# A change to a kernel

A Trainium2 kernel in Tile for eight cores. Each change is traced through the code before it is run; then its result is given, and at the end why.

## The inputs

From the reference program:

~~~python
D_MODEL = 1024
BATCH = 1
SEQ = 512
DEPTH = 1
GRID_W = 64
CTX_LEN = 256
EPS = 1e-6
N_MOD = 6
MLA_V = 128
MLA_HEADS = D_MODEL // MLA_V
MLA_NOPE = 128
MLA_ROPE = 64
MLA_QK = MLA_NOPE + MLA_ROPE
MLA_Q_RANK = 3 * D_MODEL // 4
MLA_KV_RANK = D_MODEL // 4
MLA_WIDTH = MLA_HEADS * MLA_V
ROPE_BASE = 10000.0
Q_BLOCK = 128
HG_DK = 128
HG_HEADS = D_MODEL // HG_DK
HG_DV = D_MODEL // HG_HEADS
HG_FDIM = HG_HEADS * HG_DK
HG_WIDTH = HG_HEADS * HG_DV
HG_CHUNK = 64
N_EXPERTS = 32
TOP_K = 4
D_EXPERT = D_MODEL
SWIGLU_LIMIT = 7.0
SWIGLU_ALPHA = 1.702
MOE_BLOCK = 128
IN_SPLITS = (MLA_Q_RANK, MLA_KV_RANK + MLA_ROPE, HG_FDIM, HG_FDIM, HG_FDIM, HG_WIDTH, HG_WIDTH, D_MODEL, D_MODEL)
D_IN = MLA_Q_RANK + MLA_KV_RANK + MLA_ROPE + 3 * HG_FDIM + 2 * HG_WIDTH + 2 * D_MODEL
kernel_name = 'hybrid_mla_hgrn2_moe_diffusion_block'
~~~

## The kernel

This version passes the check below. Parts that the changes do not touch are left out, as marked.

~~~python
import numpy as np
import concourse.bass as bass
from concourse import mybir
F32 = mybir.dt.float32
F16 = mybir.dt.float16
BF = mybir.dt.bfloat16
AF = mybir.ActivationFunctionType
ALU = mybir.AluOpType
AX = mybir.AxisListType
GROUPS = [list(range(8))]
EPS = 1e-6
NB = 2
NA = 8 // NB
CAP = 104
LN_EXP = "natural_log_exp_and_others"
def input_shard_spec():
    e = ("core_a", "core_b", "hbm")
    return {
        "x": (None, e, None),
        "ctx": (None, e, None),
        "c": (None, e),
        "c_ctx": (e,),
# ... lines 23 to 30 left out
def _consts():
    inv = 10000.0 ** (-np.arange(16, dtype=np.float64) / 16)
    t = np.arange(512)
    ang = np.concatenate([(t // 64)[:, None] * inv, (t % 64)[:, None] * inv], -1)
    cos, sin = np.cos(ang), np.sin(ang)
    qtab = np.concatenate([cos, cos, -sin, sin], -1).T.astype(np.float32)
    own = np.zeros((8, 96, 128), np.float32)
    for r in range(8):
        own[r, :64, :32] = cos[r * 64 : r * 64 + 64]
        own[r, :64, 32:64] = cos[r * 64 : r * 64 + 64]
        own[r, :64, 64:96] = -sin[r * 64 : r * 64 + 64]
        own[r, :64, 96:] = sin[r * 64 : r * 64 + 64]
        own[r, 64:, :64] = 1.0
    mask = np.zeros((2, 6, 32, 32), np.float32)
    for li, m in enumerate([16, 8, 4, 2, 1]):
        for s in range(32):
            for u in range(32):
                if s // (2 * m) == u // (2 * m):
                    if s % (2 * m) < m <= u % (2 * m):
                        mask[0, li, s, u] = 1
                    if u % (2 * m) < m <= s % (2 * m):
                        mask[1, li, s, u] = 1
    mask[:, 5] = np.eye(32)
    mask = np.tile(mask.transpose(2, 0, 1, 3), (4, 1, 1, 1)).reshape(128, 2 * 6 * 32)
    misc = np.zeros((128, 384), np.float32)
    misc[:, 0:128] = np.eye(128)
    misc[:, 128:256] = np.triu(np.ones((128, 128)), 1)
    misc[:, 256:384] = np.arange(1, 129)[None, :]
    s = np.arange(128)[:, None]
    t = np.arange(128)[None, :]
    dec = np.zeros((16, 128, 128), np.float32)
    dec[0] = s > t
    dec[1] = s <= t
    dec[2] = s >= t
    dec[3] = s < t
    for i, m in enumerate([64, 32, 16, 8, 4, 2]):
        b = t // (2 * m) * (2 * m)
        left = t - b < m
        dec[4 + 2 * i] = np.where(left, (s > t) & (s < b + m), (s >= b + m) & (s <= t))
        dec[5 + 2 * i] = np.where(left, (s >= t) & (s < b + m), (s >= b + m) & (s < t))
    dec = dec.transpose(1, 0, 2).reshape(128, 16 * 128)
    return [a.astype(np.float16) for a in (qtab, mask, misc, dec)] + [own.reshape(768, 128)]
def kernel(tc, ins, outs):
    nc = tc.nc
    pid = nc.partition_id()
    names = ("qtab", "mask", "misc", "dec", "own")
    consts = {n: nc.inline_tensor(a, name="c_" + n) for n, a in zip(names, _consts())}
    with nc.allow_non_contiguous_dma(reason="small strided loads"):
        _body(tc, nc, ins, outs[0], pid, consts)
def _body(tc, nc, ins, out, pid, consts):
    pe, ve, sc, gp, sy = nc.tensor, nc.vector, nc.scalar, nc.gpsimd, nc.sync
    P = tc.alloc_tile_pool(name="persist", bufs=1, side="left")
    X0 = tc.alloc_tile_pool(name="early", bufs=1, side="left")
    MA = tc.alloc_tile_pool(name="mixa", bufs=1, side="left")
    MB = tc.alloc_tile_pool(name="mixb", bufs=1, side="right")
    PS = tc.alloc_tile_pool(name="ps", bufs=2, space=bass.MemoryType.PSUM)
    def ps(tag="ps", bufs=2, dt=F32):
        return PS.tile([128, 512 if dt == F32 else 1024], dt, tag=tag, bufs=bufs, name=tag)
    def psD():
        return ps("pD", 2)
    def psA(dt=F32):
        return ps("pA", 3, dt)
    def bc(ap, shape):
        return ap.broadcast_to(shape)
    sync_dep = mybir.DependencyInfo(mybir.DependencyClass.Sync, mybir.DependencyReason.DATA)
    def gate(dma, after):
        tc.add_manual_dep(dma.ins, after.ins.name, sync_dep, reason="load order")
    stage_c = P.tile([128, 2], BF, name="stage_c")
    sc.dma_start(out=stage_c[:, 0:1], in_=ins["c"].rearrange("o p -> p o"))
    sc.dma_start(out=stage_c[:, 1:2], in_=ins["c_ctx"].rearrange("(p o) -> p o", o=1))
    x_own = X0.tile([96, 1024], BF, name="x_own")
    sy.dma_start(out=x_own[0:64, :], in_=ins["x"][0, :, :])
    sy.dma_start(out=x_own[64:96, :], in_=ins["ctx"][0, :, :])
    wmA = X0.tile([128, 2048], BF, name="wmA")
    sy.dma_start(out=wmA[:], in_=ins["w_mod"][0, :, 0:2048])
    misc = P.tile([128, 384], F16, name="misc")
    sc.dma_start(out=misc[:], in_=consts["misc"][:, :])
    ident, ltri, iota1 = misc[:, 0:128], misc[:, 128:256], misc[:, 256:384]
    gv = P.tile([128, 36], BF, name="gv")
    sc.dma_start(out=gv[:, 0:8], in_=ins["norm_mix_g"].rearrange("o (p k) -> p (o k)", k=8))
    bmod = P.tile([128, 6, 8], BF, name="bmod")
    sc.dma_start(out=bmod[:], in_=ins["b_mod"].rearrange("o (i p k) -> p (o i) k", i=6, k=8))
    gp.dma_start(out=gv[:, 32:36], in_=ins["hg_lb_logits"].rearrange("a b p -> p (a b)"))
    own_tab = P.tile([96, 128], F32, name="own_tab")
    gp.dma_start(out=own_tab[:], in_=consts["own"][bass.ds(pid * 96, 96), :])
    gp.dma_start(out=gv[:, 24:30], in_=ins["mla_q_norm_g"].rearrange("o (p k) -> p (o k)", k=6))
    gp.dma_start(out=gv[:, 30:32], in_=ins["mla_kv_norm_g"].rearrange("o (p k) -> p (o k)", k=2))
    gmix, gffn, gfin, gq, gkv = gv[:, 0:8], gv[:, 8:16], gv[:, 16:24], gv[:, 24:30], gv[:, 30:32]
    winv = ins["w_in"][0].rearrange("(p k) c -> p k c", k=8)
    wqkv = MA.tile([128, 8, 1088], BF, name="wqkv")
    wqkv_loads = [sy.dma_start(out=wqkv[:, 2 * h : 2 * h + 2, :], in_=winv[:, 2 * h : 2 * h + 2, 0:1088]) for h in range(4)]
    wh = MA.tile([128, 8, 7, 128], BF, name="wh")
    def load_wh(i):
        return sy.dma_start(out=wh[:, :, i, :], in_=winv[:, :, bass.ds(pid * 128 + (1088 + i * 1024), 128)])
    wh_loads = [load_wh(i) for i in (1, 2, 0)]
    dec = MB.tile([128, 16, 128], F16, name="dec")
    sy.dma_start(out=dec[:], in_=consts["dec"][:, :].rearrange("p (i c) -> p i c", i=16))
    wh_late = [load_wh(i) for i in (3, 4, 5, 6)]
    masks = MB.tile([128, 2, 6, 32], F16, name="masks")
    sy.dma_start(out=masks[:], in_=consts["mask"][:, :].rearrange("p (d l c) -> p d l c", d=2, l=6))
    hgg = MB.tile([128, 128], BF, name="hgg")
    sy.dma_start(out=hgg[:], in_=ins["hg_norm_g"][:, :].broadcast_to([128, 128]))
    wq = MB.tile([128, 6, 256], BF, name="wq")
    wqv = ins["w_q_b"][0].rearrange("(p k) c -> p k c", k=6)
    sy.dma_start(out=wq[:, :, 0:192], in_=wqv)
    sy.dma_start(out=wq[:, :, 192:224], in_=wqv[:, :, 160:192])
    sy.dma_start(out=wq[:, :, 224:256], in_=wqv[:, :, 128:160])
    wkv = MB.tile([128, 2, 256], BF, name="wkv")
    sy.dma_start(out=wkv[:], in_=ins["w_kv_b"][0].rearrange("(p k) c -> p k c", k=2))
    qtab = MB.tile([128, 512], F16, name="qtab")
    sy.dma_start(out=qtab[:], in_=consts["qtab"][:, :])
    wmB = X0.tile([128, 4096], BF, name="wmB")
    sy.dma_start(out=wmB[:], in_=ins["w_mod"][0, :, 2048:6144])
    sy.dma_start(out=gv[:, 8:16], in_=ins["norm_ffn_g"].rearrange("o (p k) -> p (o k)", k=8))
    sy.dma_start(out=gv[:, 16:24], in_=ins["final_norm_g"].rearrange("(p k) -> p k", k=8))
    w_rt = P.tile([128, 8, 32], BF, name="w_rt")
    sy.dma_start(out=w_rt[:], in_=ins["w_router"][0].rearrange("(p k) c -> p k c", k=8))
    b_rt = P.tile([1, 32], BF, name="b_rt")
    sy.dma_start(out=b_rt[:], in_=ins["b_router"][:, :])
    b_dn = P.tile([32, 1024], BF, name="b_dn")
    sy.dma_start(out=b_dn[:], in_=ins["b_down"].rearrange("o e c -> (o e) c"))
    b_gu = P.tile([128, 4, NA, 2 * NB], BF, name="b_gu")
    for e in range(4):
        sy.dma_start(out=b_gu[:, e], in_=ins["b_gate_up"][0, e].rearrange("(a p x) -> p a x", p=128, x=2 * NB))
    def load_gu(pool, e, tag, after=None):
        wgu = pool.tile([128, 8, 2048], BF, tag=tag, name=f"wgu{e}")
        for h in range(4):
            d = sy.dma_start(out=wgu[:, 2 * h : 2 * h + 2, :], in_=ins["w_gate_up"][0, e].rearrange("(p k) c -> p k c", k=8)[:, 2 * h : 2 * h + 2, :])
            if after is not None:
                gate(d, after)
        return wgu
    def load_dn(pool, e, tag, after=None):
        wdn = pool.tile([128, NA, NB, 1024], BF, tag=tag, name=f"wdn{e}")
        for h in range(2):
            d = sy.dma_start(out=wdn[:, 2 * h : 2 * h + 2], in_=ins["w_down"][0, e].rearrange("(a p b) c -> p a b c", p=128, b=NB)[:, 2 * h : 2 * h + 2])
            if after is not None:
                gate(d, after)
        return wdn
    sc.preload_act_table_set(LN_EXP)
    ones16 = P.tile([128, 128], F16, name="ones16")
    gp.memset(ones16[:], 1.0)
    onesbf = P.tile([128, 128], BF, name="onesbf")
    gp.memset(onesbf[:], 1.0)
    zrow = P.tile([1, 512], F16, name="zrow")
    gp.memset(zrow[:], 0.0)
    epsT = P.tile([128, 1], F32, name="epsT")
    ve.memset(epsT[:], EPS)
    identb = P.tile([128, 128], BF, name="identb")
    ve.tensor_copy(identb[:], ident)
    def sigmoid_of(dst, x, tmp):
        sc.activation(tmp, x, AF.Exp, scale=-1.0)
        sc.activation(tmp, tmp, AF.Ln, bias=1.0)
        sc.activation(dst, tmp, AF.Exp, scale=-1.0)
    def rsqrt_of(dst, ssq, n, tmp):
        sc.activation(tmp, ssq, AF.Ln, bias=epsT[0 : ssq.shape[0], :], scale=1.0 / n)
        return sc.activation(dst, tmp, AF.Exp, scale=-0.5)
    craw = P.tile([128, 2], F32, name="craw")
    ve.tensor_scalar(craw[:], stage_c[:], -40.0, None, ALU.max)
    csig = P.tile([128, 2], F32, name="csig")
    sigmoid_of(csig[:], craw[:], csig[:])
    cs = P.tile([128, 2], F16, name="cs")
# ... lines 192 to 194 left out
    for i in range(2):
        for k in range(8):
            pe.matmul(pm[:, (i * 8 + k) * 2 : (i * 8 + k) * 2 + 2], wAv[:, i, k, :], cs[:], start=True, stop=True)
    mA = P.tile([128, 32], F32, name="mA")
    mA_i = ve.tensor_copy(mA[:], pm[:, 0:32])
    for d in wqkv_loads[2:]:
        gate(d, mA_i)
    gA = P.tile([128, 8, 32], F32, name="gA")
    allgather(tc, gA, mA, "R p f -> S p R f")
    ssx = P.tile([96, 2], F32, name="ssx")
    lnx = P.tile([96, 1], F32, name="lnx")
    rsx = P.tile([96, 1], F32, name="rsx")
    junk = X0.tile([96, 1024], F16, name="junk")
    sc.activation(junk[:, 0:512], x_own[:, 0:512], AF.Square, accum_out=ssx[:, 0:1])
    ve.scalar_tensor_tensor(junk[:, 512:1024], x_own[:, 512:1024], 1.0, x_own[:, 512:1024], ALU.mult, ALU.mult, accum_out=ssx[:, 1:2])
    ve.tensor_tensor(ssx[:, 0:1], ssx[:, 0:1], ssx[:, 1:2], ALU.add)
    rsqrt_of(rsx[:], ssx[:, 0:1], 1024.0, lnx[:])
    xn = X0.tile([96, 1024], F16, name="xn")
    ve.tensor_scalar(xn[:], x_own[:], rsx[:], None, ALU.mult)
    pxn = psA(F16)
    xnv = xn[:].rearrange("t (p k) -> t k p", k=8)
    for k in range(8):
        pe.transpose(pxn[:, k * 96 : (k + 1) * 96], xnv[:, k, :], ident[0:96, 0:96])
    mods = P.tile([128, 2, 8, 2], F32, name="mods")
    ve.tensor_reduce(mods[:].rearrange("p i k v -> p (i k v)"), gA[:].rearrange("p r f -> p f r"), AX.X, ALU.add)
    ve.tensor_tensor(mods[:], mods[:], bc(bmod[:, 0:2, :].unsqueeze(3), [128, 2, 8, 2]), ALU.add)
    A1 = P.tile([128, 8, 2], F32, name="A1")
    ve.scalar_tensor_tensor(A1[:], mods[:, 1], 1.0, bc(gmix.unsqueeze(2), [128, 8, 2]), ALU.add, ALU.mult)
    hown = MA.tile([128, 8, 96], F16, name="hown")
    pxv = pxn[:, 0:768].rearrange("p (k t) -> p k t", k=8)
    for v, (a, b) in enumerate(((0, 64), (64, 96))):
        ve.tensor_tensor(hown[:, :, a:b], pxv[:, :, a:b], bc(A1[:, :, v : v + 1], [128, 8, b - a]), ALU.mult)
        hown_i = ve.tensor_tensor(hown[:, :, a:b], hown[:, :, a:b], bc(mods[:, 0, :, v : v + 1], [128, 8, b - a]), ALU.add)
    for d in wh_loads:
        gate(d, hown_i)
    hT = X0.tile([128, 8, 768], F16, name="hT")
    allgather(tc, hT, hown[:].rearrange("p k t -> p (k t)"), "R p f -> S p R f")
    hTv = hT[:].rearrange("p r (k t) -> p k r t", k=8)
    hL = MA.tile([128, 8, 512], F16, name="hL")
    hC = MA.tile([128, 8, 256], F16, name="hC")
    for k in range(8):
        ve.tensor_copy(hL[:, k, :].rearrange("p (r t) -> p r t", r=8), hTv[:, k, :, 0:64])
        sc.copy(hC[:, k, :].rearrange("p (r t) -> p r t", r=8), hTv[:, k, :, 64:96])
    pq = [psA(), psA(), ps()]
    for k in range(8):
        for j, (c0, n) in enumerate(((0, 512), (512, 512), (1024, 64))):
            pe.matmul(pq[j][0:96, 0:n], hown[:, k, :], wqkv[:, k, c0 : c0 + n], start=(k == 0), stop=(k == 7))
    ssq = MA.tile([96, 3], F32, name="ssq")
    ve.memset(ssq[:], 1.0)
    sc.activation(junk[0:64, 0:512], pq[0][0:64, 0:512], AF.Square, accum_out=ssq[0:64, 0:1])
    sc.activation(junk[0:64, 512:768], pq[1][0:64, 0:256], AF.Square, accum_out=ssq[0:64, 1:2])
    sc.activation(junk[0:96, 768:1024], pq[1][0:96, 256:512], AF.Square, accum_out=ssq[0:96, 2:3])
    ss2 = MA.tile([96, 2], F32, name="ss2")
    ve.tensor_tensor(ss2[:, 0:1], ssq[:, 0:1], ssq[:, 1:2], ALU.add)
    ve.tensor_scalar(ss2[:, 1:2], ssq[:, 2:3], 3.0, None, ALU.mult)
    rs2 = MA.tile([96, 2], F32, name="rs2")
    ln2 = MA.tile([96, 2], F32, name="ln2")
    rsqrt_of(rs2[:], ss2[:], 768.0, ln2[:])
    lat = MA.tile([96, 1152], F16, name="lat")
    sc.activation(lat[0:64, 0:512], pq[0][0:64, 0:512], AF.Copy, scale=rs2[0:64, 0:1])
    ve.tensor_scalar(lat[0:64, 512:768], pq[1][0:64, 0:256], rs2[0:64, 0:1], None, ALU.mult)
    ve.tensor_scalar(lat[0:96, 768:1024], pq[1][0:96, 256:512], rs2[0:96, 1:2], None, ALU.mult)
    kr1 = MA.tile([96, 2, 64], F32, name="kr1")
    ve.tensor_tensor(kr1[:, 0, :], pq[2][0:96, 0:64], own_tab[:, 0:64], ALU.mult)
    ve.tensor_tensor(kr1[:, 1, 0:32], pq[2][0:96, 32:64], own_tab[:, 64:96], ALU.mult)
    ve.tensor_tensor(kr1[:, 1, 32:64], pq[2][0:96, 0:32], own_tab[:, 96:128], ALU.mult)
    for h in range(2):
        ve.tensor_tensor(lat[:, 1024 + 64 * h : 1088 + 64 * h], kr1[:, 0, :], kr1[:, 1, :], ALU.add)
    snd = MA.tile([128, 672], F16, name="snd")
    pt = psA(F16)
    lqv = lat[0:64, 0:768].rearrange("t (p k) -> t k p", k=6)
    for k in range(6):
        pe.transpose(pt[:, k * 64 : (k + 1) * 64], lqv[:, k, :], ident[0:64, 0:64])
    lkv = lat[0:96, 768:1024].rearrange("t (p k) -> t k p", k=2)
    for k in range(2):
        pe.transpose(pt[:, 384 + k * 96 : 480 + k * 96], lkv[:, k, :], ident[0:96, 0:96])
    pe.transpose(pt[:, 576:672], lat[0:96, 1024:1152], ident[0:96, 0:96])
    ve.tensor_tensor(snd[:, 0:384].rearrange("p (k t) -> p k t", k=6), pt[:, 0:384].rearrange("p (k t) -> p k t", k=6), bc(gq.unsqueeze(2), [128, 6, 64]), ALU.mult)
    ve.tensor_tensor(snd[:, 384:576].rearrange("p (k t) -> p k t", k=2), pt[:, 384:576].rearrange("p (k t) -> p k t", k=2), bc(gkv.unsqueeze(2), [128, 2, 96]), ALU.mult)
    snd_i = sc.copy(snd[:, 576:672], pt[:, 576:672])
    for d in wh_late:
        gate(d, snd_i)
    G = MB.tile([128, 8, 672], F16, name="G")
    g_i = allgather(tc, G, snd, "R p f -> S p R f")
    pt = ps(dt=BF)
    xov = x_own[:].rearrange("t (p k) -> t k p", k=8)
    for k in range(8):
        pe.transpose(pt[:, k * 64 : (k + 1) * 64], xov[0:64, k, :], identb[0:64, 0:64])
    xoT = P.tile([128, 8, 64], F32, name="xoT")
    ve.tensor_copy(xoT[:], pt[:, 0:512].rearrange("p (k c) -> p k c", k=8))
    lbd = P.tile([128, 2], F32, name="lbd")
    lgv = gv[:, 32:36].rearrange("p (d two) -> p d two", two=2)
    ve.tensor_tensor(lbd[:], lgv[:, :, 0], lgv[:, :, 1], ALU.subtract)
    ve.tensor_scalar(lbd[:], lbd[:], -40.0, None, ALU.max)
    lb = P.tile([128, 2], F32, name="lb")
    sigmoid_of(lb[:], lbd[:], lb[:])
    def lat_tok(k):
        return hL[:, k, :]
    def ctx_tok(k):
        return hC[:, k, :]
    kk, ff, gtok = [], [], []
    for d in range(2):
        z = MB.tile([128, 768], F32, tag="zt", bufs=3, name="z")
        for lo, hi, tok in ((0, 512, lat_tok), (512, 768, ctx_tok)):
            p = ps()
            for k in range(8):
                pe.matmul(p[:, 0 : hi - lo], wh[:, k, 1 + d, :], tok(k), start=(k == 0), stop=(k == 7))
            ve.tensor_scalar(z[:, lo:hi], p[:, 0 : hi - lo], -40.0, None, ALU.max)
        l1 = MB.tile([128, 768], F32, tag="zt", bufs=3, name="l1")
        sc.activation(z[:], z[:], AF.Exp, scale=-1.0)
        sc.activation(l1[:], z[:], AF.Ln, bias=1.0)
        sc.activation(z[:], z[:], AF.Ln, bias=1.0, scale=lb[:, d : d + 1])
        g16 = MB.tile([128, 768], F16, name=f"g16{d}")
        ve.tensor_tensor(g16[:], z[:], l1[:], ALU.subtract)
        f_ = MB.tile([128, 768], F16, name=f"ff{d}")
        fx = l1
        sc.activation(fx[:], g16[:], AF.Exp)
        k_ = MB.tile([128, 768], F16, name=f"kk{d}")
        ve.tensor_scalar(k_[:], fx[:], -1.0, 1.0, ALU.mult, ALU.add)
        ve.tensor_copy(f_[:, 0:512], fx[:, 0:512])
        pt = psA(F16)
        for j in range(6):
            pe.transpose(pt[:, j * 128 : (j + 1) * 128], g16[:, j * 128 : (j + 1) * 128], ident)
        gt = MB.tile([128, 6, 128], F16, name=f"gt{d}")
        ve.tensor_copy(gt[:].rearrange("p a b -> p (a b)"), pt[:, 0:768])
        kk.append(k_)
        ff.append(f_)
# ... lines 322 to 325 left out
    zq = MB.tile([128, 512], F32, tag="zt", bufs=3, name="zq")
    ve.tensor_scalar(zq[:], pq_[:], -40.0, None, ALU.max)
    sq_ = MB.tile([128, 512], F32, tag="zt", bufs=3, name="sq")
    sigmoid_of(sq_[:], zq[:], sq_[:])
    qT = MB.tile([128, 512], F16, name="qT")
    ve.scalar_tensor_tensor(qT[:], pq_[:], 128.0 ** -0.5, sq_[:], ALU.mult, ALU.mult)
    vv = MB.tile([128, 6, 128], F16, name="vv")
    s7 = MB.tile([128, 4, 128], F16, name="s7")
    G8 = MB.tile([128, 4, 128], F16, name="G8")
    for t in (4, 5, 0, 1, 2, 3):
# ... lines 336 to 342 left out
        else:
            sc.copy(vv[:, t, :], p[:, 0:128])
            raw = MB.tile([128, 384], F32, tag="raw", bufs=2, name="raw")
            ve.tensor_scalar(raw[:], p[:, 128:512], -40.0, None, ALU.max)
            sgt = MB.tile([128, 384], F32, tag="sgt", bufs=2, name="sgt")
            sigmoid_of(sgt[:], raw[:], sgt[:])
            gp.tensor_copy(s7[:, t, :], sgt[:, 128:256])
            gp.tensor_tensor(raw[:, 0:128], raw[:, 0:128], sgt[:, 0:128], ALU.mult)
            gp.tensor_tensor(raw[:, 128:256], sgt[:, 256:384], hgg[:], ALU.mult)
            gp.tensor_tensor(G8[:, t, :], raw[:, 0:128], raw[:, 128:256], ALU.mult)
    pm = ps()
    wBv = wmB[:].rearrange("q (i p k) -> q i k p", i=4, k=8)
    for i in range(4):
        for k in range(8):
            pe.matmul(pm[:, i * 8 + k : i * 8 + k + 1], wBv[:, i, k, :], cs[:, 0:1], start=True, stop=True)
    mB = P.tile([128, 32], F32, name="mB")
    ve.tensor_copy(mB[:], pm[:, 0:32])
    gB = P.tile([128, 8, 32], F32, name="gB")
    allgather(tc, gB, mB, "R p f -> S p R f")
    MA.release()
    X0.release()
    E0 = tc.alloc_tile_pool(name="e0", bufs=1, side="left", reuse_waits="tile")
    LB = tc.alloc_tile_pool(name="lb", bufs=1, side="left", reuse_waits="tile")
    qn = MB.tile([128, 512], F16, name="qn")
    qr = MB.tile([128, 512], F16, name="qr")
    for c in range(2):
        p = psA()
        for k in range(6):
            pe.matmul(p[:], wq[:, k, c * 128 : (c + 1) * 128], G[:, :, k * 64 : (k + 1) * 64], start=(k == 0), stop=(k == 5))
        if c == 0:
            sc.copy(qn[:], p[:])
        else:
            ve.tensor_tensor(qr[:], p[:], qtab[:], ALU.mult)
    gus, dns = {}, {}
    gus[0] = load_gu(E0, 0, "gu", after=g_i)
    w_out_t = LB.tile([128, NA, NB, 1024], BF, tag="wo", name="w_out")
    w_out = w_out_t[:].rearrange("p a b c -> p (a b) c")
    for h in range(2):
        d = sy.dma_start(out=w_out[:, 4 * h : 4 * h + 4, :], in_=ins["w_out"][0].rearrange("(k p) c -> p k c", p=128)[:, 4 * h : 4 * h + 4, :])
        gate(d, g_i)
    dns[0] = load_dn(LB, 0, "dn0", after=g_i)
    gus[1] = load_gu(LB, 1, "gu1", after=g_i)
    kvT = MB.tile([128, 2, 8, 96], F16, name="kvT")
    for k in range(2):
        ve.tensor_copy(kvT[:, k], G[:, :, 384 + k * 96 : 480 + k * 96])
    kn = MB.tile([128, 768], F16, name="kn")
    for h in range(2):
        p = psA()
        for k in range(2):
            pe.matmul(p[:, 0:384], wkv[:, k, 0:128], kvT[:, k, 4 * h : 4 * h + 4, :].rearrange("p r c -> p (r c)"), start=(k == 0), stop=(k == 1))
        sc.copy(kn[:, h * 384 : (h + 1) * 384], p[:, 0:384])
    va = MB.tile([128, 6, 128], F16, name="va")
    for h in range(2):
        p = psA()
        for t in range(3):
            for k in range(2):
                pe.matmul(p[:, t * 128 : (t + 1) * 128], kvT[:, k].rearrange("p r c -> p (r c)")[:, (h * 3 + t) * 128 : (h * 3 + t + 1) * 128], wkv[:, k, 128:256], start=(k == 0), stop=(k == 1))
        ve.tensor_copy(va[:, 3 * h : 3 * h + 3, :].rearrange("p a b -> p (a b)"), p[:, 0:384])
    SCL = 192.0 ** -0.5
    ya = MB.tile([128, 4, 128], F32, name="ya")
    def attention(j):
        s2 = [psA(), psA()]
        for h in range(2):
            pe.matmul(s2[h][:, 0:384], qn[:, j * 128 : (j + 1) * 128], kn[:, h * 384 : (h + 1) * 384], start=True, stop=False)
            pe.matmul(s2[h][:, 0:384], qr[:, j * 128 : (j + 1) * 128], G[:, 4 * h : 4 * h + 4, 576:672], start=False, stop=True)
        mx = MB.tile([128, 4], F32, tag="mx", bufs=2, name="mx")
        for h in range(2):
            ve.reduce_max(mx[:, h : h + 1], s2[h][:, 0:384], axis=AX.X)
        ve.tensor_scalar(mx[:, 2:3], mx[:, 0:1], mx[:, 1:2], -SCL, ALU.max, ALU.mult)
        pp = MB.tile([128, 768], F16, tag="pp", bufs=2, name="pp")
        sm = MB.tile([128, 4], F32, tag="sm", bufs=2, name="sm")
        for h in range(2):
            sc.activation(pp[:, h * 384 : (h + 1) * 384], s2[h][:, 0:384], AF.Exp, scale=SCL, bias=mx[:, 2:3], accum_out=sm[:, h : h + 1])
        ve.tensor_tensor(sm[:, 2:3], sm[:, 0:1], sm[:, 1:2], ALU.add)
        ve.reciprocal(sm[:, 3:4], sm[:, 2:3])
        pt = psA(F16)
        for t in range(6):
            pe.transpose(pt[:, t * 128 : (t + 1) * 128], pp[:, t * 128 : (t + 1) * 128], ident)
        pT = MB.tile([128, 768], F16, tag="pT", bufs=2, name="pT")
        ve.tensor_copy(pT[:], pt[:, 0:768])
        py = psA()
        for t in range(6):
            pe.matmul(py[:, 0:128], pT[:, t * 128 : (t + 1) * 128], va[:, t, :], start=(t == 0), stop=(t == 5))
        ve.scalar_tensor_tensor(ya[:, j, :], py[:, 0:128], sm[:, 3:4], s7[:, j, :], ALU.mult, ALU.mult)
    GT, LE, GE, LT = (dec[:, i, :] for i in range(4))
    XS, S0, Ao = [], [], []
    pAi = ps("pZ", 1)
    pe.matmul(pAi[:], zrow[0:1, 0:128], zrow[0:1, :], start=True, stop=False)
    pAv = pAi[:].rearrange("p (j c) -> p j c", j=4)
    def decay_mm(p, gt, terms):
        for o, lst in enumerate(terms):
            for n, (j, w) in enumerate(lst):
                pe.matmul(p[:, o * 128 : (o + 1) * 128], gt[:, j, :], w, start=(n == 0), stop=(n == len(lst) - 1))
    def direction(d):
# ... lines 437 to 442 left out
        ec = MB.tile([128, 256], F16, tag="ec", bufs=1, name="ec")
        sc.activation(ec[:], p[:, 0:256], AF.Exp)
        kd = MB.tile([128, 256], F16, tag="kd", bufs=1, name="kd")
        ve.tensor_tensor(kd[:], ec[:], kk[d][:, 512:768], ALU.mult)
        pt = ps(dt=F16)
        for j in range(2):
            pe.transpose(pt[:, j * 128 : (j + 1) * 128], kd[:, j * 128 : (j + 1) * 128], ident)
        kdT = MB.tile([128, 256], F16, tag="kdT", bufs=1, name="kdT")
# ... lines 451 to 454 left out
        s0 = MB.tile([128, 128], F16, name=f"S0{d}")
# ... lines 456 to 462 left out
        es = MB.tile([128, 512], F16, tag="EX", bufs=2, name="es")
        sc.activation(es[:], p[:], AF.Exp)
        xs = MB.tile([128, 512], F16, name=f"XS{d}")
        ve.tensor_tensor(xs[:], es[:], qT[:], ALU.mult)
        XS.append(xs)
        ao = MB.tile([128, 3, 256], F16, name=f"Ao{d}")
        Ao.append(ao)
        L_, R_ = (GT, LE) if d == 0 else (GE, LT)
        X = {}
        for li, m in enumerate([256, 128, 64, 32, 16, 8, 4, 2]):
# ... lines 473 to 480 left out
            EX = MB.tile([128, 512], F16, tag="EX", bufs=2, name="EX")
            sc.activation(EX[:], p[:], AF.Exp)
            x_ = MB.tile([128, 512], F16, tag="X", bufs=6, name="X")
            def half(ap, h):
                return ap.rearrange("p (b h j) -> p b h j", h=2, j=m)[:, :, h, :]
            for h in range(2):
# ... lines 487 to 511 left out
        x1 = MB.tile([128, 512], F16, tag="X1", bufs=1, name="X1")
        ve.tensor_tensor(x1[:], qT[:], ff[d][:, 0:512], ALU.mult)
        MT = MB.tile([128, 6, 4, 32], F16, tag="MT", bufs=1, name="MT")
# ... lines 515 to 538 left out
    Ai = MB.tile([128, 512], F16, name="Ai")
# ... lines 540 to 553 left out
    sso = MB.tile([128, 4], F32, name="sso")
    junko = MB.tile([128, 512], F16, tag="EX", bufs=2, name="junko")
    for j in range(4):
        sc.activation(junko[:, j * 128 : (j + 1) * 128], pO[:, j * 128 : (j + 1) * 128], AF.Square, accum_out=sso[:, j : j + 1])
    lno = MB.tile([128, 4], F32, name="lno")
    rso = MB.tile([128, 4], F32, name="rso")
    rsqrt_of(rso[:], sso[:], 128.0, lno[:])
    yT = MB.tile([128, 512], F16, name="yT")
    y16 = MB.tile([128, 512], F16, name="y16")
    ZH = MB.tile([128, 512], F32, tag="zt", bufs=3, name="ZH")
# ... lines 564 to 570 left out
    yA = MB.tile([128, 8, 64], F16, name="yA")
    alltoall(tc, yA, yT[:].rearrange("p (s f) -> p s f", s=8), "R p S f -> S p R f")
    mod4 = P.tile([128, 4, 8], F32, name="mod4")
    ve.tensor_reduce(mod4[:].rearrange("p i k -> p (i k)"), gB[:].rearrange("p r f -> p f r"), AX.X, ALU.add)
    ve.tensor_tensor(mod4[:], mod4[:], bmod[:, 2:6, :], ALU.add)
    A4 = P.tile([128, 8], F32, name="A4")
# ... lines 577 to 582 left out
    x2T = P.tile([128, 8, 64], F32, name="x2T")
    sqb = P.tile([128, 8, 64], BF, name="sqb")
# ... lines 585 to 591 left out
    ln3 = P.tile([128, 64], F32, name="ln3")
    rs3 = P.tile([128, 64], F32, name="rs3")
    rsqrt_of(rs3[:], pss[:, 0:64], 1024.0, ln3[:])
    h2t = MB.tile([128, 8, 64], F32, tag="zt", bufs=3, name="h2t")
    ve.tensor_tensor(h2t[:], x2T[:], bc(rs3[:].unsqueeze(1), [128, 8, 64]), ALU.mult)
    h2T = P.tile([128, 8, 64], F16, name="h2T")
    ve.tensor_tensor(h2t[:], h2t[:], bc(A4[:].unsqueeze(2), [128, 8, 64]), ALU.mult)
    ve.tensor_tensor(h2T[:], h2t[:], bc(mod4[:, 1, :].unsqueeze(2), [128, 8, 64]), ALU.add)
    pt = psA(F16)
    for dt in range(8):
        pe.transpose(pt[0:64, dt * 128 : (dt + 1) * 128], h2T[:, dt, :], ident)
    hs = P.tile([64, 1024], F16, name="hs")
# ... lines 604 to 606 left out
    W = tc.alloc_tile_pool(name="moe", bufs=1, side="right", reuse_waits="tile")
    H = W.tile([128, 4, 1024], F16, name="H")
# ... lines 609 to 613 left out
    lg = P.tile([64, 32], F32, name="lg")
    ve.tensor_copy(lg[:], plg[0:64, 0:32])
    m8 = P.tile([64, 8], F32, name="m8")
    ve.max(m8[:], lg[:])
    i8 = P.tile([64, 8], mybir.dt.uint32, name="i8")
    ve.max_index(i8[:], m8[:], lg[:])
    i8f = P.tile([64, 4], F32, name="i8f")
    ve.tensor_copy(i8f[:], i8[:, 0:4])
    nm = P.tile([64, 1], F32, name="nm")
    ve.tensor_scalar(nm[:], m8[:, 0:1], -1.0, None, ALU.mult)
    pr = P.tile([64, 8], F32, name="pr")
# ... lines 625 to 627 left out
    i0 = P.tile([64, 32], F32, name="i0")
    ve.tensor_scalar(i0[:], iota1[0:64, 0:32], -1.0, None, ALU.add)
    oh = P.tile([64, 4, 32], F32, name="oh")
# ... lines 631 to 633 left out
    pwo = P.tile([64, 32], F16, name="pwo")
# ... lines 635 to 637 left out
    pwT = P.tile([32, 64], F16, name="pwT")
    ve.tensor_copy(pwT[:], ptw[0:32, 0:64])
    PW = P.tile([128, 4, 32], F16, name="PW")
    allgather(tc, PW, pwo, "R (q p) f -> S (R p) q f", sizes=dict(q=4, p=16))
    pw = W.tile([128, 4, 4], F16, name="pw")
# ... lines 643 to 648 left out
    mk = W.tile([128, 4, 4], F16, name="mk")
# ... lines 650 to 655 left out
    posm = W.tile([128, 4, 4], F32, name="posm")
    ve.scalar_tensor_tensor(posm[:].rearrange("p q e -> p (q e)"), pv, 1.0, mk[:].rearrange("p q e -> p (q e)"), ALU.add, ALU.mult)
    Ps, PTs = [], []
    prs = W.tile([CAP, 4], F32, name="prs")
    b_guf = W.tile([128, 4, NA, 2 * NB], F32, name="b_guf")
    gp.tensor_copy(b_guf[:], b_gu[:])
    for e in range(4):
        pe_t = W.tile([128, 4, CAP], F16, name=f"P{e}")
# ... lines 664 to 667 left out
    def slot_tables(e):
        ppr = ps()
        for q in range(4):
            pe.matmul(ppr[0:CAP, 0:1], Ps[e][:, q, :], pw[:, q, e : e + 1], start=(q == 0), stop=(q == 3))
        ve.tensor_copy(prs[:, e : e + 1], ppr[0:CAP, 0:1])
        pt = psA(F16)
        for q in range(4):
            pe.transpose(pt[0:CAP, q * 128 : (q + 1) * 128], Ps[e][:, q, :], ident)
        ptt = W.tile([CAP, 512], F16, name=f"PT{e}")
        ve.tensor_copy(ptt[:], pt[0:CAP, 0:512])
        PTs.append(ptt)
    yw = []
    for e in range(4):
# ... lines 681 to 685 left out
        hsel = W.tile([128, 8, CAP], F16, tag="hsel", bufs=2, name="hsel")
# ... lines 687 to 694 left out
        actT = W.tile([128, 8, CAP], F16, tag="actT", bufs=2, name="actT")
        for hf in range(2):
# ... lines 697 to 703 left out
            xg = W.tile([128, 4, CAP], F16, tag="xg", bufs=2, name="xg")
            xu = W.tile([128, 4, CAP], F16, tag="xu", bufs=2, name="xu")
# ... lines 706 to 709 left out
            sgm = W.tile([128, 4, CAP], F16, tag="sgm", bufs=2, name="sgm")
# ... lines 711 to 714 left out
        y_ = W.tile([CAP, 2, 512], F16, name=f"yw{e}")
# ... lines 716 to 720 left out
    T = tc.alloc_tile_pool(name="tail", bufs=1, side="left", reuse_waits="tile")
    x3T = T.tile([128, 8, 64], F32, name="x3T")
    sq3 = T.tile([128, 8, 64], BF, name="sq3")
# ... lines 724 to 726 left out
    for h in range(2):
        down(pe, ve, sc, ps, dns[3], actT, prs, yw[3], 3, h)
        Z = T.tile([128, 8, 256], F16, name=f"Z{h}")
# ... lines 730 to 736 left out
        RZ = T.tile([128, 8, 256], F16, name=f"RZ{h}")
# ... lines 738 to 753 left out
    ln5 = T.tile([128, 64], F32, name="ln5")
    rs5 = T.tile([128, 64], F32, name="rs5")
    rsqrt_of(rs5[:], pss[:, 0:64], 1024.0, ln5[:])
    o32 = T.tile([128, 8, 64], F32, name="o32")
    ve.tensor_tensor(o32[:], x3T[:], bc(gfin.unsqueeze(2), [128, 8, 64]), ALU.mult)
    o16 = T.tile([128, 8, 64], BF, name="o16")
    ve.tensor_tensor(o16[:], o32[:], bc(rs5[:].unsqueeze(1), [128, 8, 64]), ALU.mult)
    pt = psA(BF)
    for dt in range(8):
        pe.transpose(pt[0:64, dt * 128 : (dt + 1) * 128], o16[:, dt, :], identb[:])
    osb = T.tile([64, 1024], BF, name="osb")
    ve.tensor_copy(osb[:].rearrange("t (p k) -> t k p", k=8), pt[0:64, :].rearrange("t (k p) -> t k p", k=8))
    OG = T.tile([128, 4, 1024], BF, name="OG")
# ... lines 767 to 773 left out
    PS.release()
def down(pe, ve, sc, ps, wdn, actT, prs, y_, e, h):
    p = ps()
    for m in range(8):
        a, b = divmod(m, NB)
        pe.matmul(p[0:CAP, :], actT[:, m, :], wdn[:, a, b, :].rearrange("q (p k) -> q p k", k=8)[:, :, 4 * h : 4 * h + 4], start=(m == 0), stop=(m == 7))
    if h == 0:
        sc.activation(y_[:, h, :], p[0:CAP, :], AF.Copy, scale=prs[:, e : e + 1])
    else:
        ve.tensor_scalar(y_[:, h, :], p[0:CAP, :], prs[:, e : e + 1], None, ALU.mult)
def _coll(tc, dst, src, **kw):
    with tc.collective(replica_groups=GROUPS, shared_outs=[dst], sems=1, stream=dst.tensor.name) as cc:
        inc = cc.remote_dma_broadcast_einops(dst, src, remote_sem=cc.sems[0], **kw)
        return cc.wait_inc(cc.sems[0], inc, acquire=[dst])
def allgather(tc, dst, src, pattern, sizes=None):
    return _coll(tc, dst[:], src if isinstance(src, bass.AP) else src[:], repeat=pattern, sizes=sizes)
def alltoall(tc, dst, src, pattern):
    return _coll(tc, dst[:], src, rearrange=pattern)
~~~

## The check

Each version is built for the chip and then run in the instruction-level simulator with its race detector on. The run must end, and the outputs must be finite and agree with the reference within bounds. A version can fail by a data race, a semaphore race, a deadlock, NaN or inf, wrong values, a read of memory that it has not written, or a refusal by the build. The simulator fills memory that was never written with NaN and refuses most reads of bytes that still belong to an earlier tile. Tile gives a tile its slot at its first write; tiles of one tag take their slots in the order in which the code first writes them, while other ready work may be reordered; a deadlock over slots is found when the kernel is built.

## Change 1, to the kernel above

~~~diff
--- before.py
+++ after.py
@@ -69,11 +69,12 @@
         dec[4 + 2 * i] = np.where(left, (s > t) & (s < b + m), (s >= b + m) & (s <= t))
         dec[5 + 2 * i] = np.where(left, (s >= t) & (s < b + m), (s >= b + m) & (s < t))
     dec = dec.transpose(1, 0, 2).reshape(128, 16 * 128)
-    return [a.astype(np.float16) for a in (qtab, mask, misc, dec)] + [own.reshape(768, 128)]
+    sel = np.eye(8, dtype=np.float32).reshape(64, 1)
+    return [a.astype(np.float16) for a in (qtab, mask, misc, dec, sel)] + [own.reshape(768, 128)]
 def kernel(tc, ins, outs):
     nc = tc.nc
     pid = nc.partition_id()
-    names = ("qtab", "mask", "misc", "dec", "own")
+    names = ("qtab", "mask", "misc", "dec", "sel", "own")
     consts = {n: nc.inline_tensor(a, name="c_" + n) for n, a in zip(names, _consts())}
     with nc.allow_non_contiguous_dma(reason="small strided loads"):
         _body(tc, nc, ins, outs[0], pid, consts)
@@ -113,30 +114,37 @@
     gp.dma_start(out=gv[:, 32:36], in_=ins["hg_lb_logits"].rearrange("a b p -> p (a b)"))
     own_tab = P.tile([96, 128], F32, name="own_tab")
     gp.dma_start(out=own_tab[:], in_=consts["own"][bass.ds(pid * 96, 96), :])
-    gp.dma_start(out=gv[:, 24:30], in_=ins["mla_q_norm_g"].rearrange("o (p k) -> p (o k)", k=6))
-    gp.dma_start(out=gv[:, 30:32], in_=ins["mla_kv_norm_g"].rearrange("o (p k) -> p (o k)", k=2))
-    gmix, gffn, gfin, gq, gkv = gv[:, 0:8], gv[:, 8:16], gv[:, 16:24], gv[:, 24:30], gv[:, 30:32]
+    gall = P.tile([8, 128], BF, name="gall")
+    gp.dma_start(out=gall[0:6, :], in_=ins["mla_q_norm_g"].rearrange("o (k p) -> (o k) p", k=6))
+    gp.dma_start(out=gall[6:8, :], in_=ins["mla_kv_norm_g"].rearrange("o (k p) -> (o k) p", k=2))
+    sel = P.tile([8, 1], F16, name="sel")
+    gp.dma_start(out=sel[:], in_=consts["sel"][bass.ds(pid * 8, 8), :])
+    gmix, gffn, gfin = gv[:, 0:8], gv[:, 8:16], gv[:, 16:24]
     winv = ins["w_in"][0].rearrange("(p k) c -> p k c", k=8)
-    wqkv = MA.tile([128, 8, 1088], BF, name="wqkv")
-    wqkv_loads = [sy.dma_start(out=wqkv[:, 2 * h : 2 * h + 2, :], in_=winv[:, 2 * h : 2 * h + 2, 0:1088]) for h in range(4)]
     wh = MA.tile([128, 8, 7, 128], BF, name="wh")
     def load_wh(i):
         return sy.dma_start(out=wh[:, :, i, :], in_=winv[:, :, bass.ds(pid * 128 + (1088 + i * 1024), 128)])
-    wh_loads = [load_wh(i) for i in (1, 2, 0)]
+    load_wh(1)
+    wl = MA.tile([128, 8, 128], BF, name="wl")
+    sy.dma_start(out=wl[:], in_=winv[:, :, bass.ds(pid * 128, 128)])
+    load_wh(2)
+    wkr = MA.tile([128, 8, 64], BF, name="wkr")
+    sy.dma_start(out=wkr[:], in_=winv[:, :, 1024:1088])
+    wh_late = [load_wh(0)]
     dec = MB.tile([128, 16, 128], F16, name="dec")
-    sy.dma_start(out=dec[:], in_=consts["dec"][:, :].rearrange("p (i c) -> p i c", i=16))
-    wh_late = [load_wh(i) for i in (3, 4, 5, 6)]
+    wh_late.append(sy.dma_start(out=dec[:], in_=consts["dec"][:, :].rearrange("p (i c) -> p i c", i=16)))
+    wh_late += [load_wh(i) for i in (3, 4, 5, 6)]
     masks = MB.tile([128, 2, 6, 32], F16, name="masks")
     sy.dma_start(out=masks[:], in_=consts["mask"][:, :].rearrange("p (d l c) -> p d l c", d=2, l=6))
     hgg = MB.tile([128, 128], BF, name="hgg")
     sy.dma_start(out=hgg[:], in_=ins["hg_norm_g"][:, :].broadcast_to([128, 128]))
     wq = MB.tile([128, 6, 256], BF, name="wq")
-    wqv = ins["w_q_b"][0].rearrange("(p k) c -> p k c", k=6)
+    wqv = ins["w_q_b"][0].rearrange("(k p) c -> p k c", k=6)
     sy.dma_start(out=wq[:, :, 0:192], in_=wqv)
     sy.dma_start(out=wq[:, :, 192:224], in_=wqv[:, :, 160:192])
     sy.dma_start(out=wq[:, :, 224:256], in_=wqv[:, :, 128:160])
     wkv = MB.tile([128, 2, 256], BF, name="wkv")
-    sy.dma_start(out=wkv[:], in_=ins["w_kv_b"][0].rearrange("(p k) c -> p k c", k=2))
+    sy.dma_start(out=wkv[:], in_=ins["w_kv_b"][0].rearrange("(k p) c -> p k c", k=2))
     qtab = MB.tile([128, 512], F16, name="qtab")
     sy.dma_start(out=qtab[:], in_=consts["qtab"][:, :])
     wmB = X0.tile([128, 4096], BF, name="wmB")
@@ -197,8 +205,6 @@
             pe.matmul(pm[:, (i * 8 + k) * 2 : (i * 8 + k) * 2 + 2], wAv[:, i, k, :], cs[:], start=True, stop=True)
     mA = P.tile([128, 32], F32, name="mA")
     mA_i = ve.tensor_copy(mA[:], pm[:, 0:32])
-    for d in wqkv_loads[2:]:
-        gate(d, mA_i)
     gA = P.tile([128, 8, 32], F32, name="gA")
     allgather(tc, gA, mA, "R p f -> S p R f")
     ssx = P.tile([96, 2], F32, name="ssx")
@@ -225,7 +231,7 @@
     for v, (a, b) in enumerate(((0, 64), (64, 96))):
         ve.tensor_tensor(hown[:, :, a:b], pxv[:, :, a:b], bc(A1[:, :, v : v + 1], [128, 8, b - a]), ALU.mult)
         hown_i = ve.tensor_tensor(hown[:, :, a:b], hown[:, :, a:b], bc(mods[:, 0, :, v : v + 1], [128, 8, b - a]), ALU.add)
-    for d in wh_loads:
+    for d in wh_late:
         gate(d, hown_i)
     hT = X0.tile([128, 8, 768], F16, name="hT")
     allgather(tc, hT, hown[:].rearrange("p k t -> p (k t)"), "R p f -> S p R f")
@@ -235,47 +241,20 @@
     for k in range(8):
         ve.tensor_copy(hL[:, k, :].rearrange("p (r t) -> p r t", r=8), hTv[:, k, :, 0:64])
         sc.copy(hC[:, k, :].rearrange("p (r t) -> p r t", r=8), hTv[:, k, :, 64:96])
-    pq = [psA(), psA(), ps()]
+    snd = MA.tile([128, 876], F16, name="snd")
+    pkr = ps()
     for k in range(8):
-        for j, (c0, n) in enumerate(((0, 512), (512, 512), (1024, 64))):
-            pe.matmul(pq[j][0:96, 0:n], hown[:, k, :], wqkv[:, k, c0 : c0 + n], start=(k == 0), stop=(k == 7))
-    ssq = MA.tile([96, 3], F32, name="ssq")
-    ve.memset(ssq[:], 1.0)
-    sc.activation(junk[0:64, 0:512], pq[0][0:64, 0:512], AF.Square, accum_out=ssq[0:64, 0:1])
-    sc.activation(junk[0:64, 512:768], pq[1][0:64, 0:256], AF.Square, accum_out=ssq[0:64, 1:2])
-    sc.activation(junk[0:96, 768:1024], pq[1][0:96, 256:512], AF.Square, accum_out=ssq[0:96, 2:3])
-    ss2 = MA.tile([96, 2], F32, name="ss2")
-    ve.tensor_tensor(ss2[:, 0:1], ssq[:, 0:1], ssq[:, 1:2], ALU.add)
-    ve.tensor_scalar(ss2[:, 1:2], ssq[:, 2:3], 3.0, None, ALU.mult)
-    rs2 = MA.tile([96, 2], F32, name="rs2")
-    ln2 = MA.tile([96, 2], F32, name="ln2")
-    rsqrt_of(rs2[:], ss2[:], 768.0, ln2[:])
-    lat = MA.tile([96, 1152], F16, name="lat")
-    sc.activation(lat[0:64, 0:512], pq[0][0:64, 0:512], AF.Copy, scale=rs2[0:64, 0:1])
-    ve.tensor_scalar(lat[0:64, 512:768], pq[1][0:64, 0:256], rs2[0:64, 0:1], None, ALU.mult)
-    ve.tensor_scalar(lat[0:96, 768:1024], pq[1][0:96, 256:512], rs2[0:96, 1:2], None, ALU.mult)
+        pe.matmul(pkr[0:96, 0:64], hown[:, k, :], wkr[:, k, :], start=(k == 0), stop=(k == 7))
     kr1 = MA.tile([96, 2, 64], F32, name="kr1")
-    ve.tensor_tensor(kr1[:, 0, :], pq[2][0:96, 0:64], own_tab[:, 0:64], ALU.mult)
-    ve.tensor_tensor(kr1[:, 1, 0:32], pq[2][0:96, 32:64], own_tab[:, 64:96], ALU.mult)
-    ve.tensor_tensor(kr1[:, 1, 32:64], pq[2][0:96, 0:32], own_tab[:, 96:128], ALU.mult)
+    ve.tensor_tensor(kr1[:, 0, :], pkr[0:96, 0:64], own_tab[:, 0:64], ALU.mult)
+    ve.tensor_tensor(kr1[:, 1, 0:32], pkr[0:96, 32:64], own_tab[:, 64:96], ALU.mult)
+    ve.tensor_tensor(kr1[:, 1, 32:64], pkr[0:96, 0:32], own_tab[:, 96:128], ALU.mult)
+    kr2 = MA.tile([96, 128], F16, name="kr2")
     for h in range(2):
-        ve.tensor_tensor(lat[:, 1024 + 64 * h : 1088 + 64 * h], kr1[:, 0, :], kr1[:, 1, :], ALU.add)
-    snd = MA.tile([128, 672], F16, name="snd")
-    pt = psA(F16)
-    lqv = lat[0:64, 0:768].rearrange("t (p k) -> t k p", k=6)
-    for k in range(6):
-        pe.transpose(pt[:, k * 64 : (k + 1) * 64], lqv[:, k, :], ident[0:64, 0:64])
-    lkv = lat[0:96, 768:1024].rearrange("t (p k) -> t k p", k=2)
-    for k in range(2):
-        pe.transpose(pt[:, 384 + k * 96 : 480 + k * 96], lkv[:, k, :], ident[0:96, 0:96])
-    pe.transpose(pt[:, 576:672], lat[0:96, 1024:1152], ident[0:96, 0:96])
-    ve.tensor_tensor(snd[:, 0:384].rearrange("p (k t) -> p k t", k=6), pt[:, 0:384].rearrange("p (k t) -> p k t", k=6), bc(gq.unsqueeze(2), [128, 6, 64]), ALU.mult)
-    ve.tensor_tensor(snd[:, 384:576].rearrange("p (k t) -> p k t", k=2), pt[:, 384:576].rearrange("p (k t) -> p k t", k=2), bc(gkv.unsqueeze(2), [128, 2, 96]), ALU.mult)
-    snd_i = sc.copy(snd[:, 576:672], pt[:, 576:672])
-    for d in wh_late:
-        gate(d, snd_i)
-    G = MB.tile([128, 8, 672], F16, name="G")
-    g_i = allgather(tc, G, snd, "R p f -> S p R f")
+        ve.tensor_tensor(kr2[:, 64 * h : 64 * h + 64], kr1[:, 0, :], kr1[:, 1, :], ALU.add)
+    pt = ps(dt=F16)
+    pe.transpose(pt[:, 0:96], kr2[:], ident[0:96, 0:96])
+    ve.tensor_copy(snd[:, 768:864], pt[:, 0:96])
     pt = ps(dt=BF)
     xov = x_own[:].rearrange("t (p k) -> t k p", k=8)
     for k in range(8):
@@ -292,8 +271,28 @@
         return hL[:, k, :]
     def ctx_tok(k):
         return hC[:, k, :]
+    def latents():
+        pg_ = psA()
+        pe.matmul(pg_[:, 0:1], gall[:], sel[:], start=True, stop=True)
+        gown = MA.tile([128, 1], F32, name="gown")
+        ve.tensor_copy(gown[:], pg_[:, 0:1])
+        sql = MA.tile([128, 768], BF, name="sql")
+        for lo, hi, tok in ((0, 512, lat_tok), (512, 768, ctx_tok)):
+            p = psA()
+            for k in range(8):
+                pe.matmul(p[:, 0 : hi - lo], wl[:, k, :], tok(k), start=(k == 0), stop=(k == 7))
+            sc.activation(sql[:, lo:hi], p[:, 0 : hi - lo], AF.Square)
+            ve.tensor_scalar(snd[:, lo:hi], p[:, 0 : hi - lo], gown[:], None, ALU.mult)
+        pm_ = psA()
+        for t in range(6):
+            pe.matmul(pm_[:, t : t + 1], sql[:, t * 128 : (t + 1) * 128], onesbf[:, 0:1], start=True, stop=True)
+        ve.tensor_copy(snd[:, 864:876].bitcast(F32), pm_[:, 0:6])
+    G = MB.tile([128, 8, 876], F16, name="G")
     kk, ff, gtok = [], [], []
     for d in range(2):
+        if d == 1:
+            latents()
+            g_i = allgather(tc, G, snd, "R p f -> S p R f")
         z = MB.tile([128, 768], F32, tag="zt", bufs=3, name="z")
         for lo, hi, tok in ((0, 512, lat_tok), (512, 768, ctx_tok)):
             p = ps()
@@ -368,7 +367,7 @@
     for c in range(2):
         p = psA()
         for k in range(6):
-            pe.matmul(p[:], wq[:, k, c * 128 : (c + 1) * 128], G[:, :, k * 64 : (k + 1) * 64], start=(k == 0), stop=(k == 5))
+            pe.matmul(p[:], wq[:, k, c * 128 : (c + 1) * 128], G[:, k, 0:512], start=(k == 0), stop=(k == 5))
         if c == 0:
             sc.copy(qn[:], p[:])
         else:
@@ -382,37 +381,53 @@
         gate(d, g_i)
     dns[0] = load_dn(LB, 0, "dn0", after=g_i)
     gus[1] = load_gu(LB, 1, "gu1", after=g_i)
-    kvT = MB.tile([128, 2, 8, 96], F16, name="kvT")
-    for k in range(2):
-        ve.tensor_copy(kvT[:, k], G[:, :, 384 + k * 96 : 480 + k * 96])
+    sums = MB.tile([128, 10], F32, name="sums")
+    Gs = G[:, :, 864:876].bitcast(F32)
+    ve.tensor_reduce(sums[:, 0:4], Gs[:, 0:6, 0:4].rearrange("p r t -> p t r"), AX.X, ALU.add)
+    ve.tensor_tensor(sums[:, 4:10], Gs[:, 6, :], Gs[:, 7, :], ALU.add)
+    ve.tensor_scalar(sums[:, 4:10], sums[:, 4:10], 3.0, None, ALU.mult)
+    lnk = MB.tile([128, 10], F32, name="lnk")
+    rsk = MB.tile([128, 10], F32, name="rsk")
+    rsqrt_of(rsk[:], sums[:], 768.0, lnk[:])
+    SCL = 192.0 ** -0.5
+    qsc = MB.tile([128, 2, 4], F32, name="qsc")
+    ve.tensor_scalar(qsc[:, 0, :], rsk[:, 0:4], SCL, None, ALU.mult)
+    ve.tensor_scalar(qsc[:, 1, :], rsk[:, 0:4], -SCL, None, ALU.mult)
+    dg = MB.tile([128, 768], F16, tag="pp", bufs=2, name="dg")
+    for t in range(6):
+        ve.tensor_scalar(dg[:, t * 128 : (t + 1) * 128], ident, rsk[:, 4 + t : 5 + t], None, ALU.mult)
+    rsr = MB.tile([128, 768], F16, tag="pT", bufs=2, name="rsr")
     kn = MB.tile([128, 768], F16, name="kn")
-    for h in range(2):
+    for lo, hi in ((0, 512), (512, 768)):
+        p = psA()
+        pe.matmul(p[:, 0 : hi - lo], ones16[:], dg[:, lo:hi], start=True, stop=True)
+        sc.copy(rsr[:, lo:hi], p[:, 0 : hi - lo])
         p = psA()
         for k in range(2):
-            pe.matmul(p[:, 0:384], wkv[:, k, 0:128], kvT[:, k, 4 * h : 4 * h + 4, :].rearrange("p r c -> p (r c)"), start=(k == 0), stop=(k == 1))
-        sc.copy(kn[:, h * 384 : (h + 1) * 384], p[:, 0:384])
+            pe.matmul(p[:, 0 : hi - lo], wkv[:, k, 0:128], G[:, 6 + k, lo:hi], start=(k == 0), stop=(k == 1))
+        ve.tensor_tensor(kn[:, lo:hi], p[:, 0 : hi - lo], rsr[:, lo:hi], ALU.mult)
     va = MB.tile([128, 6, 128], F16, name="va")
-    for h in range(2):
+    for t0, n in ((0, 4), (4, 2)):
         p = psA()
-        for t in range(3):
+        for t in range(n):
             for k in range(2):
-                pe.matmul(p[:, t * 128 : (t + 1) * 128], kvT[:, k].rearrange("p r c -> p (r c)")[:, (h * 3 + t) * 128 : (h * 3 + t + 1) * 128], wkv[:, k, 128:256], start=(k == 0), stop=(k == 1))
-        ve.tensor_copy(va[:, 3 * h : 3 * h + 3, :].rearrange("p a b -> p (a b)"), p[:, 0:384])
-    SCL = 192.0 ** -0.5
+                pe.matmul(p[:, t * 128 : (t + 1) * 128], G[:, 6 + k, (t0 + t) * 128 : (t0 + t + 1) * 128], wkv[:, k, 128:256], start=(k == 0), stop=(k == 1))
+        ve.tensor_tensor(va[:, t0 : t0 + n, :], p[:, 0 : n * 128].rearrange("p (a b) -> p a b", a=n), bc(rsk[:, 4 + t0 : 4 + t0 + n].unsqueeze(2), [128, n, 128]), ALU.mult)
     ya = MB.tile([128, 4, 128], F32, name="ya")
     def attention(j):
         s2 = [psA(), psA()]
-        for h in range(2):
-            pe.matmul(s2[h][:, 0:384], qn[:, j * 128 : (j + 1) * 128], kn[:, h * 384 : (h + 1) * 384], start=True, stop=False)
-            pe.matmul(s2[h][:, 0:384], qr[:, j * 128 : (j + 1) * 128], G[:, 4 * h : 4 * h + 4, 576:672], start=False, stop=True)
+        spans = ((0, 512, 0, 64), (512, 768, 64, 96))
+        for h, (lo, hi, ra, rb) in enumerate(spans):
+            pe.matmul(s2[h][:, 0 : hi - lo], qn[:, j * 128 : (j + 1) * 128], kn[:, lo:hi], start=True, stop=False)
+            pe.matmul(s2[h][:, 0 : hi - lo], qr[:, j * 128 : (j + 1) * 128], G[:, :, 768 + ra : 768 + rb], start=False, stop=True)
         mx = MB.tile([128, 4], F32, tag="mx", bufs=2, name="mx")
-        for h in range(2):
-            ve.reduce_max(mx[:, h : h + 1], s2[h][:, 0:384], axis=AX.X)
-        ve.tensor_scalar(mx[:, 2:3], mx[:, 0:1], mx[:, 1:2], -SCL, ALU.max, ALU.mult)
+        for h, (lo, hi, _, _) in enumerate(spans):
+            ve.reduce_max(mx[:, h : h + 1], s2[h][:, 0 : hi - lo], axis=AX.X)
+        ve.tensor_scalar(mx[:, 2:3], mx[:, 0:1], mx[:, 1:2], qsc[:, 1, j : j + 1], ALU.max, ALU.mult)
         pp = MB.tile([128, 768], F16, tag="pp", bufs=2, name="pp")
         sm = MB.tile([128, 4], F32, tag="sm", bufs=2, name="sm")
-        for h in range(2):
-            sc.activation(pp[:, h * 384 : (h + 1) * 384], s2[h][:, 0:384], AF.Exp, scale=SCL, bias=mx[:, 2:3], accum_out=sm[:, h : h + 1])
+        for h, (lo, hi, _, _) in enumerate(spans):
+            sc.activation(pp[:, lo:hi], s2[h][:, 0 : hi - lo], AF.Exp, scale=qsc[:, 0, j : j + 1], bias=mx[:, 2:3], accum_out=sm[:, h : h + 1])
         ve.tensor_tensor(sm[:, 2:3], sm[:, 0:1], sm[:, 1:2], ALU.add)
         ve.reciprocal(sm[:, 3:4], sm[:, 2:3])
         pt = psA(F16)
~~~

### Trace

1. Hunks in order.
- `_consts`, `kernel`: a fifth fp16 constant `sel`, [64,1], and its name.
- Loads: `gall` [8,128] BF and `sel` [8,1] F16 in P replace `gv[:, 24:32]`. `wqkv` is replaced by `wl` [128,8,128] and `wkr` [128,8,64]. `dec` and `load_wh(0)` join `wh_late`. `wq` and `wkv` take "(k p) c".
- The `mA_i` gates go, and `wh_late` is gated on `hown_i`.
- The token-local latent block goes. `snd` is 876 wide, and `pkr`, `kr2` and one transpose remain.
- `latents()` runs at `d == 1`, and `G` becomes [128,8,876].
- `qn`/`qr` read `G[:, k, 0:512]`. `sums`, `rsk`, `qsc`, `dg` and `rsr` are new, and `kn`, `va` and `attention` use spans of 512 and 256.

2. Do names and constants still pair? The list is qtab, mask, misc, dec, sel, then own, and `names` has the same order. `np.eye(8)` flattened puts a one at 9r. Rows pid*8 to pid*8+7 therefore hold a one at local row pid: core 0 row 0, core 3 row 27 = 24+3, core 7 row 63 = 56+7. Each core gets its own one-hot column.

3. Does `gown` hold the right gamma? `gall[0:6]` takes q gamma as (k p), and `gall[6:8]` takes kv gamma. `pe.matmul(pg_[:, 0:1], gall[:], sel[:])` contracts 8 partitions, giving gall[pid, p] on partition p. Core 5 gets q gamma 640..767 and core 6 gets kv gamma 0..127. Both DMAs fill all 8 rows before the matmul. BF stationary against F16 moving uses two 2-byte floats, accumulated in fp32. `sel` is written by its own DMA on all 8 partitions.

4. Do the columns of `wl` match? `ds(pid * 128, 128)` covers 0..1023: q rank is 0..767 on cores 0-5, kv rank 768..1023 on cores 6-7. `wkr` takes 1024:1088, the rope columns of IN_SPLITS. With partition p on core r holding feature 128r+p, `wq` must present row k*128+p, and "(k p) c -> p k c" with k=6 does. `wkv` pairs k=0,1 with `G[:, 6 + k]`. The changed permutation is applied at both ends.

5. Are all bytes of `snd` written before the gather? Columns 0:512 and 512:768 come from the two trips of `latents`. Columns 768:864 come from `ve.tensor_copy(snd[:, 768:864], pt[:, 0:96])`, a [96,128] transpose giving 128 partitions by 96. Columns 864:876 are six fp32. The byte offset is 1728 = 4*432, and the G row is 1752 bytes = 4*438, so every fp32 view is aligned. 864+12 = 876, leaving no gap.

6. Are the sums of squares placed by token? `pm_[:, t]` is sql block t transposed times `onesbf[:, 0:1]`, so partition = token in tile t and the sum is over 128 features. Six single matmuls with start=True share a bank. The Trainium skill's PSUM page says `first_mm` clears bits and not data, and none of these accumulates, so every column survives. In `va`, each t closes its k pair before the next start, so no partial sum is exposed.

7. Could ScalarE and VectorE collide reading `p` in `latents` (`AF.Square` and `tensor_scalar`)? They share one bank, which would be an error if unordered. These are one tile's two readers, and Tile serializes two engines on a bank. They run one after the other.

8. Is token order consistent? hL is r*64+t, hC is r*32+t, and latents write lat 0:512 then ctx 512:768. The rope operand `G[:, :, 768+ra : 768+rb]` with (0,64) yields 8*64 = 512 in r,t order, and (64,96) yields 8*32 = 256. kr2 rows 0:64 are lat and 64:96 ctx, matching `own_tab`. `va` tiles 0..3 are lat and 4,5 ctx, and the `pp` transposes use the same six tiles. The softmax sees the same 768 keys on both sides.

9. Is the normalisation equal? q: `sums[:, 0:4]` adds ranks 0..5, divided by 768. kv: ranks 6 and 7, times 3, over 768, which is a mean over 256 with eps unchanged. Query scale is linear, so leaving qn and qr raw and using `qsc[:, 0, j]` on partition = query token gives the same score. The rope key stays unscaled, as before. The bias is max times `qsc[:, 1, j]` = -SCL*rs. rs is positive, so the maximum commutes and the exponent is at most about 0. The two pointer scalars of that `tensor_scalar` are both F32, so they share a dtype, as required.

10. `rsr`: dg block t is ident times rsk[:, 4+t]. `ones16` contracted with it puts rs of token c in every partition, and `kn` is multiplied columnwise. `va` has tokens on partitions, and `rsk[:, 4+t0 : 4+t0+n]` is broadcast over 128. For t0=4, n=2 it reads columns 8,9 of 10, in bounds. The VectorE product for `kn` has one PSUM input and one SBUF input, so the one-PSUM-input rule holds.

11. Precision: raw latents and raw qn in F16, squares in BF. A BF square errs near 2^-9 at random and averages over 768 or 256 terms. Overflow would need latents times gamma, or raw qn or qr, beyond F16 range. The old code fed the same unit-scale projections through normalisation, and h is RMS-normalised, so magnitudes stay modest unless the unseen weights are large.

12. Slots: `pp` and `pT` have bufs=2 and equal [128,768] F16 shapes. dg and rsr take first slots, and their last readers precede the first attention's second use. In `latents`, the pA order is pg_, p, p, pm_. The fourth reuses pg_'s bank after the `gown` copy, which depends on nothing later. PSUM stays at 2+2+3+1 banks, and 512 fp32 fills exactly one.

13. Can the gate deadlock? `load_wh(0)` on sync waits for `hown_i`, which needs gA, bmod and gmix (ScalarE queue), x_own and wmA (sync, earlier). `wh(1)`, `wl`, `wh(2)` and `wkr` are ahead of it. Nothing needed for `hown_i` sits behind. `g_i` needs hT, wl and snd, and d=0 ungated weight 1. The E0/LB loads waiting on `g_i` are issued after `wmB`, so gB is not held. Collective order gA, hT, G, gB is the same on every core.

14. `snd` lives in MA until the gather reads it, and MA.release comes later. The new pools carry `reuse_waits="tile"`, so sql, wl and snd readers are awaited. `gv[:, 24:32]` is unwritten now, and no printed line reads it.

15. Space: MB gains 3264 for G plus the small tiles, loses 3072 for kvT, and P gains about 300 bytes. Net is roughly 0.7 KiB in the later P+E0+LB+MB phase. `direction` is partly left out, and that total is not formed here. MA shrinks by well over 12 KiB.

16. Weighing: no fault follows from the printed lines. The riskiest new access is the fp32 view `G[:, :, 864:876].bitcast(F32)`, closed by `ve.tensor_copy(snd[:, 864:876].bitcast(F32), pm_[:, 0:6])` ahead of the gather and by the 4-byte row pitch. Residual risks are space by a few hundred bytes and F16 rounding. The forecast is a pass.

Verdict before the run: it passes the check (chance of passing: 83 in 100).

### Result

The version produced NaN or inf.

~~~text
concourse.bass_interp.WorkerFailure: Worker process crashed during simulation: 1 (exit code 1), 2 (exit code 1), 3 (exit code 1), 4 (exit code 1), 5 (exit code 1), 6 (exit code 1), 7 (exit code 1), 8 (exit code 1)
Worker 1 raised bass_rust.NonfiniteError: snd_277 has 22 nan elements, 0.019620433789954338%
(The other workers' errors are in this exception's `raised`, and on stderr.)
~~~

## Why change 1 failed

Another version passed the same check. Against the failing version:

~~~diff
--- before.py
+++ after.py
@@ -241,7 +241,8 @@
     for k in range(8):
         ve.tensor_copy(hL[:, k, :].rearrange("p (r t) -> p r t", r=8), hTv[:, k, :, 0:64])
         sc.copy(hC[:, k, :].rearrange("p (r t) -> p r t", r=8), hTv[:, k, :, 64:96])
-    snd = MA.tile([128, 876], F16, name="snd")
+    snd32 = MA.tile([128, 438], F32, name="snd32")
+    snd = snd32[:].bitcast(F16)
     pkr = ps()
     for k in range(8):
         pe.matmul(pkr[0:96, 0:64], hown[:, k, :], wkr[:, k, :], start=(k == 0), stop=(k == 7))
@@ -287,12 +288,13 @@
         for t in range(6):
             pe.matmul(pm_[:, t : t + 1], sql[:, t * 128 : (t + 1) * 128], onesbf[:, 0:1], start=True, stop=True)
         ve.tensor_copy(snd[:, 864:876].bitcast(F32), pm_[:, 0:6])
-    G = MB.tile([128, 8, 876], F16, name="G")
+    G32 = MB.tile([128, 8, 438], F32, name="G32")
+    G = G32[:].bitcast(F16)
     kk, ff, gtok = [], [], []
     for d in range(2):
         if d == 1:
             latents()
-            g_i = allgather(tc, G, snd, "R p f -> S p R f")
+            g_i = allgather(tc, G32, snd32, "R p f -> S p R f")
         z = MB.tile([128, 768], F32, tag="zt", bufs=3, name="z")
         for lo, hi, tok in ((0, 512, lat_tok), (512, 768, ctx_tok)):
             p = ps()
~~~

The cause is a dtype mismatch between the bytes of `snd` and the dtype they are moved as. `ve.tensor_copy(snd[:, 864:876].bitcast(F32), pm_[:, 0:6])` stores six fp32 sums per partition inside an F16 tile. `allgather(tc, G, snd, ...)` then sends the whole tile as F16. Each sum becomes two half-words, and the low one is just low mantissa bits. It reads as F16 NaN when its five exponent bits are all ones and its fraction is non-zero.

The numbers fit. 22 / 0.00019620434 = 112128 = 128 × 876, so all of `snd` was scanned as F16. It holds 128 × 6 = 768 low halves. If their bits were uniform, about 768 / 32 = 24 would have that exponent. The message names `snd`, not the reader, which is likely the broadcast.

The repair allocates `snd32` and `G32` as F32, keeps F16 views, and gathers the F32 tiles. The bytes are unchanged, so it only satisfies the check. It is also robust. A finite F16 is at most 0x7BFF in magnitude, and an fp32 NaN or inf needs a top half of at least 0x7F80, so packed finite F16 pairs never look nonfinite.

On a chip only the checker objects: the gather moves the same bytes and `Gs` reads them back as fp32.

The trace in hindsight. Step 5 visited the place and stopped short. It proved that columns 864:876 are written and that "every fp32 view is aligned", then closed on "leaving no gap". It never asked which dtype the next reader, `allgather(tc, G, snd, "R p f -> S p R f")`, gives those bytes. Step 16 repeated this, calling the `G[:, :, 864:876].bitcast(F32)` view the riskiest access and closing it by the write and the row pitch. The view was the safe end. The F16 send before it was not.

The printed code was enough. `snd` is declared F16, both ends of the fp32 payload use `.bitcast(F32)`, and the gather between them does not. The check lists NaN or inf as a failure of its own, beside wrong values, and with 768 arbitrary low halves per core at least one F16 NaN is nearly certain.

The alignment, one-hot, token-order and normalisation arithmetic of steps 2 to 10 recounts correctly, and the passing version keeps all of it. The residual risks named in step 16, space and F16 rounding, did not bite there.

To carry over. When a change packs fp32 values into a 2-byte tile through `bitcast`, check the dtype of every access that moves the whole tile, collectives included. Under this checker an F16 read of fp32 low halves can report NaN although no value is wrong.
